# A change to a kernel

A Trainium2 kernel in raw Bass. Each change is traced through the code before it is run; then its result is given, and at the end why.

## The inputs

From the reference program:

~~~python
D_MODEL = 2048
BATCH = 1
SEQ = 256
DEPTH = 2
N_MEM = 256
HEAD_DIM = 128
N_MEM_HEADS = 4
MEM_W = N_MEM_HEADS * HEAD_DIM
MIX_W = D_MODEL - MEM_W
DN_HEADS = MIX_W // HEAD_DIM
DN_CHUNK = 64
CONV_W = 5
GM_GROUPS = MIX_W // HEAD_DIM
GM_CHUNK = 128
FFN_HIDDEN = 4 * D_MODEL
N_MIXERS = 2
N_DN_LAYERS = (DEPTH + 1) // 2
N_GM_LAYERS = DEPTH // 2
DN_IN = 4 * MIX_W + 4 * DN_HEADS + MEM_W
GM_IN = 2 * MIX_W + MEM_W
RMS_EPS = 1e-6
L2_EPS = 1e-6
kernel_name = "bidir_hybrid_deltanet_gmlp_memxattn"
_drawn_inputs = setup_inputs
def setup_inputs(seed: int = 0) -> dict:
    key = jax.random.key(seed)
    ks = jax.random.split(key, 24)
    f32 = jnp.float32
    nrm = lambda k, shape, scale: jax.random.normal(k, shape, f32) * scale
    gain = lambda k, shape: 1.0 + 0.05 * jax.random.normal(k, shape, f32)
    dt = jnp.exp(jax.random.uniform(ks[5], (N_DN_LAYERS, 2, DN_HEADS), f32)
                 * (np.log(0.1) - np.log(0.001)) + np.log(0.001))
    return {
        "x": nrm(ks[0], (BATCH, SEQ, D_MODEL), 1.0),
        "mem": nrm(ks[1], (BATCH, N_MEM, D_MODEL), 1.0),
        "mem_norm_g": gain(ks[2], (D_MODEL,)),
        "tok_norm_g": gain(ks[3], (DEPTH, D_MODEL)),
        "dn_w_in": nrm(ks[4], (N_DN_LAYERS, D_MODEL, DN_IN), D_MODEL ** -0.5),
        "dn_conv_w": nrm(ks[6], (N_DN_LAYERS, CONV_W, 3 * MIX_W), CONV_W ** -0.5),
        "dn_a_log": jnp.log(jax.random.uniform(ks[7], (N_DN_LAYERS, 2, DN_HEADS), f32, 1.0, 16.0)),
        "dn_dt_bias": dt + jnp.log(-jnp.expm1(-dt)),
        "dn_out_norm_g": gain(ks[8], (N_DN_LAYERS, HEAD_DIM)),
        "gm_w_in": nrm(ks[9], (N_GM_LAYERS, D_MODEL, GM_IN), D_MODEL ** -0.5),
        "gm_v_norm_g": gain(ks[10], (N_GM_LAYERS, MIX_W)),
        "gm_w_s": nrm(ks[11], (N_GM_LAYERS, GM_GROUPS, GM_CHUNK, GM_CHUNK), 0.5 * GM_CHUNK ** -0.5),
        "gm_b_s": gain(ks[12], (N_GM_LAYERS, GM_GROUPS, GM_CHUNK)),
        "mem_w_kv": nrm(ks[13], (DEPTH, D_MODEL, 2 * MEM_W), D_MODEL ** -0.5),
        "tok_w_out": nrm(ks[14], (DEPTH, MIX_W + MEM_W, D_MODEL), (MIX_W + MEM_W) ** -0.5),
        "ffn_norm_g": gain(ks[15], (DEPTH, D_MODEL)),
        "ffn_w1": nrm(ks[16], (DEPTH, D_MODEL, FFN_HIDDEN), D_MODEL ** -0.5),
        "ffn_w2": nrm(ks[17], (DEPTH, FFN_HIDDEN, D_MODEL), FFN_HIDDEN ** -0.5),
        "final_norm_g": gain(ks[18], (D_MODEL,)),
    }
def setup_inputs(seed=0):
    import zlib
    import numpy as np
    out = dict(_drawn_inputs(seed))
    spreads = {}
    factors = {'mem_norm_g': 8.0, 'gm_v_norm_g': 21.964, 'gm_b_s': 11.13, 'dn_out_norm_g': 3.748}
    for name, (base, spread) in spreads.items():
        noise = np.random.default_rng([zlib.crc32(name.encode()), seed]).standard_normal(out[name].shape)
        drawn = base * np.exp(spread * noise) if base else spread * noise
        out[name] = __import__('jax').numpy.asarray(drawn.astype(out[name].dtype))
    for name, factor in factors.items():
        out[name] = (out[name] * factor).astype(out[name].dtype)
    return out
~~~

## The kernel

This version passes the check below. Parts that the changes do not touch are left out, as marked.

~~~python
from contextlib import ExitStack
from itertools import chain
import numpy as np
import concourse.bass as bass
from concourse import mybir
F32 = mybir.dt.float32
F32R = mybir.dt.float32r
ACT = mybir.ActivationFunctionType
ALU = mybir.AluOpType
AX = mybir.AxisListType
P = 128
D = 2048
SEQ = 256
HD = 128
NH = 12
MIX = NH * HD
CONV = 5
HID = 8192
NB = 512
KT = D // P
SLABS = 8
STAGE = 22528
SLOTS = 8
EPS = 1e-6
LEVELS = (2, 4, 8, 16, 32, 64)
# ... lines 26 to 32 stand in the diff
    i = np.arange(P)
    upper = i[:, None] <= i[None, :]
    c = np.zeros((P, C_ALL), np.float32)
    c[:, C_ID:C_ID + P] = np.eye(P)
    c[:, C_UP:C_UP + P] = upper
    c[:, C_LO:C_LO + P] = upper.T
    c[:, C_BIGF:C_BIGF + P] = np.where(upper, 0.0, BIG)
    c[:, C_BIGB:C_BIGB + P] = np.where(upper.T, 0.0, BIG)
    first = (i[:, None] % 2 == 1) & (i[None, :] == i[:, None] - 1)
    c[:, C_M1L:C_M1L + P] = -first.astype(np.float32)
    c[:, C_M1T:C_M1T + P] = -first.T.astype(np.float32)
    c[:, C_ONE:C_ONE + P] = 1.0
    j = np.arange(HALF)
# ... lines 46 to 51 stand in the diff
R_FFN = (25, 60)
R_GM = 49
B_QM, B_DN, B_GM = 4, 5, 53
B_OUT = (17, 60)
B_FFN = (21, 64)
# ... lines 57 to 66 stand in the diff
A_DN2 = A_MIX0 + 4
A_MIX0B = A_DN2 + DN_AUX
A_FN0 = A_MIX0B + 2
A_FFN0 = A_FN0 + 8
A_TN1 = A_FFN0 + 32
A_WS = A_TN1 + 8
A_SG = A_WS + 3
A_ATT1 = A_SG + 6
A_MIX1 = A_ATT1 + 12
A_FN1 = A_MIX1 + 6
A_FFN1 = A_FN1 + 8
A_FFN = (A_FFN0, A_FFN1)
assert DN_AUX % 4 == 0
# ... lines 80 to 86 stand in the diff
N_SMALL = 93
def level_aux(l, direction, what):
    return DI + 6 * l + 2 * (l > 1) + {"Y": 0, "XT": 2, "XY": 4}[what] + direction
def encoder_trunk(nc, x, mem, consts, mem_norm_g, tok_norm_g, dn_w_in, dn_conv_w, dn_a_log, dn_dt_bias,
                  dn_out_norm_g, gm_w_in, gm_v_norm_g, gm_w_s, gm_b_s, mem_w_kv, tok_w_out, ffn_norm_g,
                  ffn_w1, ffn_w2, final_norm_g, out):
    ctx = ExitStack()
    sem_of = {}
    def sem(name):
        if name not in sem_of:
            sem_of[name] = ctx.enter_context(nc.semaphore(name))
        return sem_of[name]
    def sb(stack, name, shape, dt=F32):
        return stack.enter_context(nc.sbuf_tensor(name, shape, dt))
    with ctx:
        cst = sb(ctx, "cst", [P, C_ALL])
        dn = ExitStack()
        r1 = sb(dn, "r1", [P, 6192])
        tok = sb(dn, "tok", [P, 3, 2, NB])
        kqT = sb(dn, "kqT", [P, 2, 4, SEQ])
        Y = sb(dn, "Y", [P, 2, 8, P])
        attnT = sb(dn, "attnT", [P, 2, 2, 4, P])
        state_out = sb(dn, "state_out", [P, 2, 2, NB])
        pairY = sb(dn, "pairY", [P, 2, 4, P])
        gall = sb(dn, "gall", [P, 2 * G_ROWS, NH])
# ... lines 112 to 117 stand in the diff
        rs = sb(dn, "rs", [P, 3, 2, 4])
        before = ExitStack()
        wg_both = sb(before, "wg_both", [P, KT, 96], F32R)
        wg_hi, wg_lo = wg_both[:, :, 0:48], wg_both[:, :, 48:96]
        gate_T = sb(before, "gate_T", [P, SEQ])
        before.close()
        projections = sb(dn, "projections", [P, 3 * 2 * NB + 16])
        dn.close()
# ... lines 126 to 140 left out
        stage = sb(ctx, "stage", [P, STAGE])
        w_hi = sb(ctx, "w_hi", [P, SLOTS, NB], F32R)
# ... lines 143 to 162 left out
        zeros = sb(ctx, "zeros", [P, HALF])
        banks = [ctx.enter_context(nc.psum_tensor(f"pair{i}", [P, NB], F32)) for i in range(4)]
        aux = [ctx.enter_context(nc.psum_tensor(f"aux{i}", [P, NB], F32)) for i in range(4)]
# ... lines 166 to 168 left out
        ktok = Y[:].rearrange("p d (m h) i -> p d m (h i)", m=2)
# ... lines 170 to 176 left out
        NT = r1[:, 0:2048].rearrange("p (d m h i) -> p d m h i", d=2, m=2, h=4)
        XL = r1[:, 2048:4096].rearrange("p (d m h i) -> p d m h i", d=2, m=2, h=4)
        XoddT = r1[:, 4096:5120].rearrange("p (d c i) -> p d c i", d=2, c=4)
        XT0 = r1[:, 5120:6144].rearrange("p (m h i) -> p m h i", m=2, h=4)
        Xodd = r1[:, 5120:6144].rearrange("p (d x j) -> p d x j", d=2, x=8)
        Wmat = [XT0, XL[:, 1]]
# ... lines 183 to 190 stand in the diff
        kdec = [by_head(tok[:, 1, d]) for d in range(2)]
        v_tok = [by_head(tok[:, 2, m]) for m in range(2)]
        mem_tok = r1[:, 0:4096].rearrange("p (m d) -> p m d", m=2)
        junk_early = [attnT[:].rearrange("p a b h i -> p (a b h i)"), state_out[:].rearrange("p a b n -> p (a b n)")]
        early = dict(q=r1[:, 4096:5120].rearrange("p (m c) -> p m c", m=2),
                     qT=r1[:, 5120:6144].rearrange("p (h t) -> p h t", h=4),
# ... lines 197 to 202 left out
        ident = cst[:, C_ID:C_ID + P]
        ones = cst[:, C_ONE:C_ONE + P]
# ... lines 205 to 219 left out
        def drained(e, n, rounds=0):
            e.wait_ge(aux_drained[n % 4], rounds + (n // 4 + 2))
# ... lines 222 to 250 left out
        def _(sp):
# ... lines 252 to 277 left out
            sp.dma_start(cst[:, 0:P], consts[:, 0:P]).then_inc(sem("identity_loaded"), 16)
# ... lines 279 to 287 left out
            for half in range(2):
                cols = slice(half * (D // 2), (half + 1) * (D // 2))
# ... lines 290 to 301 left out
            sp.dma_start(cst[:, P:], consts[:, P:]).then_inc(sem("consts_loaded"), 16)
# ... lines 303 to 323 left out
            sp.dma_start(vgain[:], gm_v_norm_g[0:1].broadcast_to([P, MIX])).then_inc(sem("vgain_loaded"), 16)
# ... lines 325 to 329 left out
            sp.dma_start(final_gain, final_norm_g.rearrange("(a d) -> a d", a=1)
                         .broadcast_to([P, D])).then_inc(sem("final_gain_loaded"), 16)
# ... lines 332 to 339 left out
        def _(pe):
# ... lines 341 to 356 left out
            def proj_block(B, R, parity, fill=None, between=None):
                for s in range(SLABS):
                    if fill is not None:
                        drained(pe, fill[s])
# ... lines 361 to 363 left out
            def transposes(n, pieces, rounds=0):
                may_fill(pe, n, rounds)
                for col, src in pieces:
                    w = src.shape[0]
                    t = pe.transpose(aux[n % 4][0:src.shape[1], col:col + w], src, cst[0:w, C_ID:C_ID + w])
                t.then_inc(aux_filled[n % 4], 1)
# ... lines 370 to 372 left out
            def block_steps(B, R, fill=None):
                for s in range(SLABS):
                    if fill is not None:
                        drained(pe, fill[s])
# ... lines 377 to 412 left out
            def gates():
# ... lines 414 to 420 left out
                drained(pe, n)
# ... lines 422 to 426 left out
                pe.wait_ge(sem("consts_loaded"), 16)
                pe.wait_ge(sem("gate_steps"), 9)
                b = aux[n % 4]
                for m in range(2):
                    row = 2 * (G_G + m)
                    for d, c in ((0, C_UP), (1, C_LO)):
                        pe.matmul(b[:, m * 24 + d * 12:m * 24 + d * 12 + 12], cst[:, c:c + P],
                                  gall[:, row + d, :], start=True, stop=True)
                    mm = pe.matmul(b[:, 48 + m * 24:72 + m * 24], ones, gall[:, row:row + 2, :], start=True, stop=True)
                mm.then_inc(aux_filled[n % 4], 1)
                yield
            def attention(layer, n0, R):
# ... lines 439 to 444 left out
                for m in range(2):
                    for hp in range(2):
                        n = n0 + 2 + 2 * m + hp
                        drained(pe, n0 + hp)
# ... lines 449 to 460 left out
                for hp in range(2):
                    n = n0 + 10 + hp
                    drained(pe, n0 + 6 + 2 * hp)
                    drained(pe, n0 + 7 + 2 * hp)
# ... lines 465 to 472 left out
            def deltanet(g, base, rnd):
                bank = lambda n: aux[(base + n) % 4]
                fill = lambda n: may_fill(pe, base + n, rnd)
                have = lambda n: drained(pe, base + n, rnd)
                done = lambda mm, n: mm.then_inc(aux_filled[(base + n) % 4], 1)
                def product(n, lhs, rhs, width, mats, part=slice(0, P)):
                    fill(n)
                    for i in range(mats):
                        mm = pe.matmul(bank(n)[part, i * width:(i + 1) * width], lhs(i), rhs(i), start=True, stop=True)
                    done(mm, n)
                def by_tokens(X, n0):
                    pe.wait_ge(sem("silu_done"), g * 3 + (X + 1))
                    for m in range(2):
                        transposes(base + n0 + m,
                                   [(k * P, conv[X][:, k, m * P:(m + 1) * P]) for k in range(4)], rnd)
                for X in range(3):
                    for m in range(2):
                        pe.wait_ge(result_drained[m], g * 4 + (R_DN + X + 4))
# ... lines 491 to 496 stand in the diff
                yield
                by_tokens(1, DD + 2)
                yield
                yield
                for X in range(2):
                    for m in range(2):
                        have(DD + 2 * X + m)
                    for hp in range(2):
                        pair_transposes(base + DE + 2 * X + hp, tok[:, X], hp, rnd)
# ... lines 506 to 513 stand in the diff
                    have(DE + n)
                for m in range(2):
                    for hp in range(2):
                        n = DG + 2 * m + hp
                        fill(n)
                        for k in range(2):
                            hh = 2 * hp + k
                            mm = pe.matmul(bank(n)[:, k * 256:(k + 1) * 256], kqT[:, 1, hh, m * P:(m + 1) * P],
                                           kqT[:, 0:2, hh, m * P:(m + 1) * P], start=True, stop=True)
                        done(mm, n)
                yield
                yield
                for d in range(2):
                    for m in range(2):
# ... lines 528 to 533 stand in the diff
                    even = lambda c, d: XL[:, d, c // 2, 2 * (c % 2):2 * (c % 2) + 2, :].rearrange(
                        "p h (b two s) -> p h b two s", two=2, s=s)[:, :, :, 0, :]
                    for d in range(2):
                        pe.wait_ge(sem("odd_rows_ready"), g * 2 * len(LEVELS) + (2 * l + d + 1))
                        if l == 0:
                            if d == 0:
# ... lines 540 to 542 left out
                        else:
                            have(level_aux(l - 1, d, "XY"))
                        product(level_aux(l, d, "Y"), lambda c: two_of(NTodd, d, c), lambda c: even(c, d), P, 4)
                    for d in range(2):
                        pe.wait_ge(sem("odd_columns_ready"), g * 2 * len(LEVELS) + (2 * l + d + 1))
                        transposes(base + level_aux(l, d, "XT"),
                                   [(c * P, two_of(Xodd, d, c)) for c in range(4)], rnd)
                    yield
                    for d in range(2):
                        have(level_aux(l, d, "Y"))
                        have(level_aux(l, d, "XT"))
                        product(level_aux(l, d, "XY"), lambda c: XoddT[:, d, c, :], lambda c: pairY[:, d, c, :], P, 4)
                    if l == 1:
# ... lines 556 to 571 stand in the diff
                                lambda i: v_tok[d][:, 2 * hp + i, :], P, 2)
                yield
                for d in range(2):
                    have(DWV + 2 * d)
                    have(DWV + 2 * d + 1)
# ... lines 577 to 581 left out
                for X, n in ((1, DKS), (0, DQS)):
                    for d in range(2):
                        if X == 1:
                            have(DST + d)
                        product(n + d, lambda i: kqT[:, X, i, (1 - d) * P:(2 - d) * P], lambda i: S[:, d, i, :], P, 4)
                yield
                for d in range(2):
                    have(DKS + d)
                    product(DWR + d, lambda i: Wmat[d][:, 1 - d, i, :], lambda i: v_tok[1 - d][:, i, :], P, 4)
                yield
                for d in range(2):
                    have(DWR + d)
# ... lines 594 to 606 left out
            def projection_part(part, t, R):
                for n in range(4):
                    for j, p in enumerate(part):
                        if p < 6:
                            drained(pe, mix_fill[0][p])
                        else:
                            pe.wait_ge(sem("attention_split"), 1)
                        slab(t // 8, t % 8, R + n, (R + n) % 2, 2 * p, xT_hi, xT_lo, j == 0, j == len(part) - 1)
# ... lines 615 to 619 left out
            beside(deltanet(2, A_DN2, 0), projection_part(PART_A, 8 * B_OUT[0], R_OUT[0]), ALONE)
# ... lines 621 to 630 left out
            def ffn(layer, next_steps, next_fill=None):
                for half in range(2):
# ... lines 633 to 642 left out
                    def down(i, c, between):
                        for s in range(16):
                            if s == 4 and between is not None:
                                between()
                            drained(pe, A_FFN[layer] + s, half * 4)
# ... lines 648 to 659 left out
            def mixing():
# ... lines 661 to 665 left out
                for q in range(3):
                    drained(pe, A_WS + q)
# ... lines 668 to 685 left out
            def out_block(n):
                for s in range(SLABS):
                    if s < 6:
                        drained(pe, mix_fill[1][s])
# ... lines 690 to 705 left out
        def _(act):
            def split(B, s):
                for kt in (2 * s, 2 * s + 1):
                    slot = kt % SLOTS
                    act.wait_ge(landed[slot], B * 32 + 16 * (kt // SLOTS + 1))
                    act.activation(w_hi[:, slot], raw[:, slot], ACT.Copy).then_inc(hi_ready, 1)
# ... lines 712 to 733 left out
            def operand_hi(n, p, gain):
                filled(act, n)
                if gain is None:
                    act.activation(xT_hi[:, 2 * p:2 * p + 2, :], pair(n), ACT.Copy).then_inc(sem("xT_hi_ready"), 2)
# ... lines 738 to 757 left out
            drained(act, A_SMALL)
# ... lines 759 to 777 left out
            act.activation(wg_hi[:], wg, ACT.Copy).then_inc(sem("gate_hi"), 1)
# ... lines 779 to 827 left out
            def deltanet(g, base, rnd):
                fil = lambda n: filled(act, base + n, rnd)
                bank = lambda n: aux[(base + n) % 4]
                halves = lambda n: bank(n)[:].rearrange("p (k t) -> p k t", k=2)
                free = lambda ins, n: freed(ins, base + n)
# ... lines 833 to 835 left out
                def squares(X):
                    for m in range(2):
                        n = DD + 2 * X + m
                        fil(n)
                        act.activation(sq[:, 2 * X + m], bank(n)[:].rearrange("p (h i) -> p h i", h=4), ACT.Square
                                       ).then_inc(sem("head_squares"), 1)
                for X in range(3):
                    if X == 2:
                        fil(DA + 5)
                    for n in (2 * X, 2 * X + 1):
                        fil(DA + n)
                        c = 2 * (n % 2)
                        for k in range(2):
                            w = conv_w[:, bass.ds(g * 4 + (CONV // 2 * 36 + X * 12 + c + k), 1)]
                            act.activation(conv[X][:, c + k], halves(DA + n)[:, k], ACT.Copy, scale=w
                                           ).then_inc(sem("centre_tap"), 1)
                        free(act.activation(xpad[X][:, c:c + 2, 2:2 + SEQ], halves(DA + n), ACT.Copy), DA + n)
# ... lines 853 to 863 left out
                for X in range(2):
                    for hp in range(2):
                        n = DE + 2 * X + hp
                        fil(n)
                        free(act.activation(kqT[:, X, 2 * hp:2 * hp + 2, :], halves(n), ACT.Copy), n)
                yield
                for f in range(4):
                    drained(act, base + DF + f, rnd)
                    act.activation(NT[:, f // 2, f % 2], NT[:, f // 2, f % 2], ACT.Exp).then_inc(sem("decay_ready"), 1)
# ... lines 873 to 875 left out
                def odd_rows(s):
                    for d in range(2):
                        act.activation(NTodd[:, d].rearrange("p x (b s) -> p x b s", s=s),
                                       NT[:, d].rearrange("p m h (b two s) -> p (m h) b two s", two=2, s=s)[:, :, :, 1, :],
                                       ACT.Copy).then_inc(sem("odd_rows_ready"), 1)
                for m in range(2):
                    n = DH + 2 + m
# ... lines 883 to 893 stand in the diff
                        if l > 0:
                            drained(act, base + level_aux(l - 1, d, "XY"), rnd)
                        elif d == 0:
                            act.wait_ge(sem("x0_vector"), g * 2 + 2)
                        else:
                            act.wait_ge(sem("x0_pool"), g * 4 + 4)
                        act.activation(Xodd[:, d].rearrange("p x (b s) -> p x b s", s=s),
                                       XL[:, d].rearrange("p m h (b two s) -> p (m h) b two s", two=2, s=s)[:, :, :, 1, :],
                                       ACT.Copy).then_inc(sem("odd_columns_ready"), 1)
                    for d in range(2):
                        n = level_aux(l, d, "XT")
                        fil(n)
                        free(act.activation(XoddT[:, d].rearrange("p c i -> p (c i)"), bank(n)[:], ACT.Copy), n)
                    if l + 1 < len(LEVELS):
                        odd_rows(LEVELS[l + 1])
                    if l == 1:
                        silu(2)
                    yield
                    if l == 1:
                        for m in range(2):
# ... lines 914 to 925 stand in the diff
                    fil(DST + d)
                    free(act.activation(S[:, d], by_head(bank(DST + d)[:]), ACT.Copy), DST + d)
                yield
                yield
                yield
                for d in range(2):
                    drained(act, base + DO2 + d, rnd)
                for m in range(2):
                    act.activation(sq[:, m], by_head(o[:, m]), ACT.Square).then_inc(sem("out_squares"), 1)
# ... lines 935 to 960 left out
            act.activation(xT_hi[:, 12:16, :], moT[0], ACT.Copy).then_inc(sem("xT_hi_ready"), 4)
            beside(deltanet(2, A_DN2, 0), out_part(8 * B_OUT[0], 24), ALONE)
# ... lines 963 to 969 left out
            def hidden(layer, half, it, j):
                for q in range(2):
                    n = A_FFN[layer] + 2 * j + q
                    filled(act, n, half * 4 + it)
                    act.activation(hid_hi[:, bass.ds(it * 8 + (4 * j + 2 * q), 2), :], pair(n), ACT.Copy
# ... lines 975 to 1037 left out
            def out_split():
# ... lines 1039 to 1043 left out
                act.activation(xT_hi[:, 12:16, :], moT[1], ACT.Copy).then_inc(sem("xT_hi_ready"), 4)
# ... lines 1045 to 1060 left out
            for half in range(2):
                t = xn_late[:, 0, half * (D // 2):(half + 1) * (D // 2)]
                act.activation(t, t, ACT.Copy, scale=rstd[:, 0, 0:1]).then_inc(sem("output_ready0"), 1)
        @block.vector
        def _(dve):
# ... lines 1066 to 1094 left out
            def sum_squares(src, junk, m, k=0):
                dve.tensor_tensor_reduce(out=junk, in0=src, in1=src, scale=1.0, scalar=0.0, op0=ALU.mult,
                                         op1=ALU.add, accum_out=stat[:, k, m:m + 1]).then_inc(sem(f"squares_summed{m}"), 1)
# ... lines 1098 to 1113 left out
            def over(v, n):
                return v.unsqueeze(1).broadcast_to([P, n, v.shape[1]])
# ... lines 1116 to 1124 left out
            drained(dve, A_SMALL)
# ... lines 1126 to 1140 left out
            dve.tensor_tensor(wg_lo[:], wg, wg_hi[:].bitcast(F32), ALU.subtract).then_inc(sem("gate_weights_split"), 1)
# ... lines 1142 to 1147 left out
            def gates():
# ... lines 1149 to 1153 left out
                freed(dve.tensor_tensor(gate_T[0:96, :], gate_T[0:96, :], aux[n % 4][0:96, SEQ:], ALU.add), n)
# ... lines 1155 to 1158 left out
                for m in range(2):
                    dve.tensor_scalar(gt[:, m], aux[n % 4][:, m * 96:m * 96 + 48], rstd[:, 0, m:m + 1], None, ALU.mult
                                      ).then_inc(sem("gate_scaled"), 1)
                dve.wait_ge(sem("gate_scaled"), 2)
                for m in range(2):
                    e = dve.scalar_tensor_tensor(out=gt[:, m], in0=aux[n % 4][:, m * 96 + 48:m * 96 + 96],
                                                 scalar=rstd[:, 0, m:m + 1], in1=gt[:, m], op0=ALU.mult, op1=ALU.add)
# ... lines 1166 to 1168 left out
                drained(dve, n)
                dve.wait_ge(sem("gate_rows_loaded"), 32)
                dve.tensor_tensor(gtmp[:, 0], gt[:, :, 0:24], over(rows24[:, 1], 2), ALU.add).then_inc(steps, 1)
                dve.wait_ge(steps, 1)
                dve.tensor_scalar(gtmp[:, 1], gtmp[:, 0], -1.0, None, ALU.mult).then_inc(steps, 1)
# ... lines 1174 to 1179 left out
                dve.tensor_tensor(gtmp[:, 0], gtmp[:, 0], gtmp[:, 4], ALU.add).then_inc(steps, 1)
                dve.wait_ge(steps, 5)
                dve.tensor_tensor(gtmp[:, 0], gtmp[:, 0], over(rows24[:, 0], 2), ALU.mult).then_inc(steps, 1)
                dve.wait_ge(steps, 6)
                gm = lambda a: gall[:, 2 * a:2 * a + 4, :].rearrange("p (m d) h -> p m (d h)", m=2)
                dve.tensor_scalar(gm(G_G), gtmp[:, 0], -1.0, None, ALU.mult).then_inc(steps, 1)
                dve.tensor_scalar(gtmp[:, 3], gtmp[:, 3], 1.0, None, ALU.add).then_inc(steps, 1)
# ... lines 1187 to 1192 left out
                drained(dve, n)
                dve.tensor_copy(gm(G_GC), gx[:, 0:48].rearrange("p (m c) -> p m c", m=2)).then_inc(steps, 1)
                dve.tensor_tensor(gtmp[:, 0].rearrange("p m c -> p (m c)"), gx[:, 48:96], gx[:, 0:48], ALU.subtract
# ... lines 1196 to 1198 left out
                dve.tensor_scalar(gm(G_NEG), gm(G_EGC), -1.0, None, ALU.mult).then_inc(steps, 1)
                yield
            def attention(layer, n0):
                prob = buffers[layer]["prob"]
                yield
                for j in range(4):
# ... lines 1205 to 1209 left out
                    dve.tensor_scalar(nmax[:, 2 * j:2 * j + 2], amax[:, 2 * j:2 * j + 2], -(HD ** -0.5), None, ALU.mult
# ... lines 1211 to 1213 left out
                for j in range(4):
                    drained(dve, n0 + 2 + j)
                dve.reciprocal(arec[:], asum[:]).then_inc(sem("sum_inverse"), 1)
                dve.wait_ge(sem("sum_inverse"), layer + 1)
                for j in range(4):
                    t = prob[:, j // 2, 2 * (j % 2):2 * (j % 2) + 2, :]
                    dve.tensor_tensor(t, t, arec[:, 2 * j:2 * j + 2].unsqueeze(2).broadcast_to([P, 2, SEQ]), ALU.mult
# ... lines 1221 to 1225 left out
            def deltanet(g, base, rnd):
                fil = lambda n: filled(dve, base + n, rnd)
                have = lambda n: drained(dve, base + n, rnd)
                bank = lambda n: aux[(base + n) % 4]
                heads = lambda n: by_head(bank(n)[:])
                free = lambda ins, n: freed(ins, base + n)
                beta = lambda m, d, hh: gs[:, 2 * (G_BETA + m) + d, hh:hh + 1]
                taps = sem("conv_tap")
                def convolve(X, *steps):
                    for i in steps:
                        tap = (0, 1, 3, 4)[i]
                        if i == 0:
                            have(DA + 2 * X)
                            have(DA + 2 * X + 1)
                        for c in range(4):
                            w = conv_w[:, bass.ds(g * 4 + (tap * 36 + X * 12 + c), 1)]
                            if i > 0:
                                dve.wait_ge(taps, g * 48 + (16 * X + 4 * (i - 1) + c + 1))
                            dve.scalar_tensor_tensor(out=conv[X][:, c], in0=xpad[X][:, c, tap:tap + SEQ], scalar=w,
                                                     in1=conv[X][:, c], op0=ALU.mult, op1=ALU.add).then_inc(taps, 1)
                def square_sums(X):
                    for m in range(2):
                        dve.wait_ge(sem("head_squares"), g * 4 + (2 * X + m + 1))
                        dve.tensor_reduce(ss[:, X, m], sq[:, 2 * X + m], AX.X, ALU.add).then_inc(sem("head_sums"), 1)
                    f = float(HD) if X == 0 else 1.0
                    dve.wait_ge(sem("head_sums"), g * 6 + (3 * X + 2))
                    dve.tensor_scalar(ss[:, X], ss[:, X], f, f * EPS, ALU.mult, ALU.add).then_inc(sem("head_sums"), 1)
                def normalise(X):
                    for m in range(2):
# ... lines 1255 to 1260 stand in the diff
                convolve(0, 2, 3)
                yield
                convolve(1, 0, 1)
                yield
# ... lines 1265 to 1276 stand in the diff
                yield
                convolve(2, 1)
# ... lines 1279 to 1286 stand in the diff
                for m in range(2):
                    for hp in range(2):
                        n = DG + 2 * m + hp
                        fil(n)
                        view = bank(n)[:].rearrange("p (k two i) -> p k two i", k=2, two=2)
                        for d in range(2):
                            dve.tensor_tensor(attnT[:, d, m, 2 * hp:2 * hp + 2, :], view[:, :, 0, :],
                                              NT[:, d, m, 2 * hp:2 * hp + 2, :], ALU.mult).then_inc(sem("attn_ready"), 1)
                        dve.wait_ge(sem("attn_ready"), g * 8 + (2 * (2 * m + hp) + 2))
                        for d in range(2):
                            for k in range(2):
                                hh = 2 * hp + k
                                e = dve.scalar_tensor_tensor(out=NT[:, d, m, hh, :], in0=view[:, k, 1, :],
                                                             scalar=beta(m, d, hh), in1=NT[:, d, m, hh, :],
                                                             op0=ALU.mult, op1=ALU.mult)
                                if (d, k) != (1, 1):
                                    e.then_inc(sem("n_part"), 1)
                        free(e, n)
                yield
                yield
                for m in range(2):
                    n = DH + m
                    fil(n)
# ... lines 1310 to 1315 stand in the diff
                    for d in range(2):
                        n = level_aux(l, d, "Y")
                        fil(n)
                        for side in range(2):
                            part = slice(side * HALF, (side + 1) * HALF)
                            e = dve.tensor_tensor(pairY[part, d, :, part], heads(n)[part, :, part],
                                                  mask[part].unsqueeze(1).broadcast_to([HALF, 4, HALF]), ALU.mult)
                            if side == 0:
                                e.then_inc(sem("y_half"), 1)
                        free(e, n)
                    if l == 0:
                        convolve(2, 2)
                    yield
                    for d in range(2):
                        n = level_aux(l, d, "XY")
                        fil(n)
                        t = XL[:, d].rearrange("p m h (b two s) -> p (m h) b two s", two=2, s=s)[:, :, :, 0, :]
                        free(dve.tensor_tensor(t, t, bank(n)[:].rearrange("p (x b s) -> p x b s", x=8, s=s),
                                               ALU.subtract), n)
                    if l == 0:
                        convolve(2, 3)
                    yield
                yield
                def new_values(d, m, n, heads_of=slice(0, 4)):
                    fil(n)
                    k = heads_of.stop - heads_of.start
                    b = gs[:, 2 * (G_BETA + m) + d, heads_of].unsqueeze(2).broadcast_to([P, k, P])
                    free(dve.tensor_tensor(v_new[d][:, heads_of], heads(n)[:, 0:k], b, ALU.mult), n)
                for d in range(2):
                    for hp in range(2):
                        new_values(d, d, DWV + 2 * d + hp, slice(2 * hp, 2 * hp + 2))
                yield
                for d in range(2):
                    fil(DO1 + d)
                    free(dve.tensor_copy(o[:, d], bank(DO1 + d)[:]), DO1 + d)
                yield
                for n, kind in ((DKS, G_NEG), (DQS, G_EGC)):
                    for d in range(2):
                        m = 1 - d
                        fil(n + d)
                        if n == DQS:
                            have(DO1 + m)
                        dst = v_tok[m] if n == DKS else by_head(o[:, m])
                        for i in range(4):
                            e = dve.scalar_tensor_tensor(out=dst[:, i], in0=heads(n + d)[:, i],
                                                         scalar=gs[:, 2 * (kind + m) + d, i:i + 1],
                                                         in1=dst[:, i], op0=ALU.mult, op1=ALU.add)
                            if i < 3:
                                e.then_inc(sem("head_part"), 1)
                        free(e, n + d)
# ... lines 1366 to 1369 left out
                for d in range(2):
                    m = 1 - d
                    fil(DO2 + d)
                    have(DQS + d)
                    free(dve.tensor_tensor(o[:, m], o[:, m], bank(DO2 + d)[:], ALU.add), DO2 + d)
                for m in range(2):
                    dve.wait_ge(sem("out_squares"), g * 2 + (m + 1))
                    dve.tensor_reduce(ss[:, 2, m], sq[:, m], AX.X, ALU.add).then_inc(sem("out_sums"), 1)
                dve.wait_ge(sem("out_sums"), g * 3 + 2)
                dve.tensor_scalar(ss[:, 2], ss[:, 2], 1.0 / HD, EPS, ALU.mult, ALU.add).then_inc(sem("out_sums"), 1)
                yield
                dve.wait_ge(sem("out_rstd"), g + 1)
                for m in range(2):
                    om = by_head(o[:, m])
                    dve.tensor_tensor(om, om, rows(rs[:, 2, m], P), ALU.mult).then_inc(sem("out_normed"), 1)
                for m in range(2):
                    dve.wait_ge(result_drained[m], g * 4 + (R_DN + 3))
                for m in range(2):
                    dve.wait_ge(sem("out_normed"), g * 2 + (m + 1))
                    t = mix[:, m, bass.ds(g * NB, NB)]
                    dve.tensor_tensor(t, o[:, m], t, ALU.mult).then_inc(sem("mixed"), 1)
# ... lines 1391 to 1403 left out
            def out_part(part, t, R):
                for n in range(4):
                    for j in range(len(part)):
                        split((t + 2) // 8, (t + 2) % 8)
                        if j == len(part) - 1:
                            slab_done(dve, t)
                            for m in range(2):
                                v = h[:, m, n * NB:(n + 1) * NB]
                                free_result(dve.tensor_tensor(v, v, banks[2 * ((R + n) % 2) + m][:], ALU.add), m)
# ... lines 1413 to 1417 left out
            dve.tensor_tensor(xT_lo[:, 12:16, :], moT[0], xT_hi[:, 12:16, :].bitcast(F32), ALU.subtract
                              ).then_inc(sem("attention_split"), 1)
            beside(deltanet(2, A_DN2, 0), out_part(PART_A, 8 * B_OUT[0], R_OUT[0]), ALONE)
# ... lines 1421 to 1489 left out
            def mixing():
# ... lines 1491 to 1494 left out
                for m in range(2):
                    dve.scalar_tensor_tensor(out=vg[:, m], in0=vg[:, m], scalar=rstd[:, 1, m:m + 1], in1=vgain[:],
                                             op0=ALU.mult, op1=ALU.mult).then_inc(sem("v_normalised"), 1)
                    yield
                for m in range(2):
                    for q in range(3):
# ... lines 1501 to 1503 left out
                        freed(dve.tensor_tensor(by_head(mix[:, m, q * NB:(q + 1) * NB]), by_head(aux[n % 4][:]),
                                                rows(bias, P), ALU.add), n)
                    yield
            def gate(b):
                for m in range(2):
                    dve.wait_ge(result_drained[m], R_GM + 4 + b + 3)
                for m in range(2):
                    if b == 0:
                        for q in range(3):
                            drained(dve, A_SG + 3 * m + q)
                    t = mix[:, m, b * NB:(b + 1) * NB]
                    dve.tensor_tensor(t, t, ug[:, m, b * NB:(b + 1) * NB], ALU.mult).then_inc(sem("gated"), 1)
# ... lines 1516 to 1519 left out
            def out_split():
                for step, pairs in enumerate(MIX_REFILL):
                    if step == 1:
                        gate(1)
                    if step == 8:
                        gate(2)
                        dve.wait_ge(sem("xT_hi_ready"), 92)
                        dve.tensor_tensor(xT_lo[:, 12:16, :], moT[1], xT_hi[:, 12:16, :].bitcast(F32), ALU.subtract
# ... lines 1528 to 1544 left out
            dve.tensor_reduce(stat[:, 0], parts[:], AX.X, ALU.add).then_inc(sem("final_sums"), 1)
            dve.wait_ge(sem("gained"), 8)
            norm_known(dve, N_FINAL)
            for half in range(2):
                t = xn_late[:, 1, half * (D // 2):(half + 1) * (D // 2)]
                dve.tensor_scalar(t, t, rstd[:, 0, 1:2], None, ALU.mult).then_inc(sem("output_ready1"), 1)
        @block.gpsimd
        def _(pool):
            def inverse_root(dst, src, width, mult, eps, name, first):
                pool.tensor_scalar(dst, src, mult, eps, ALU.mult, ALU.add).then_inc(sem(name), 1)
                pool.wait_ge(sem(name), first + 1)
# ... lines 1556 to 1562 left out
            pool.memset(zeros[:], 0.0).then_inc(sem("filled_constants"), 1)
# ... lines 1564 to 1568 left out
            pool.wait_ge(sem("gate_exps"), 6)
            for hp in range(2):
                drained(pool, A_ATT0 + 10 + hp)
            def deltanet(g, base, rnd):
                fil = lambda n: filled(pool, base + n, rnd)
                have = lambda n: drained(pool, base + n, rnd)
# ... lines 1575 to 1594 stand in the diff
                    pool.tensor_tensor(v_pad[:, :, c:c + 2], z, z, ALU.add).then_inc(sem("v_padded"), 1)
                for X in range(2):
                    pool.wait_ge(sem("head_sums"), g * 6 + (3 * X + 3))
                    pool.tensor_tensor(flat(rs[:, X]), flat(ss[:, X]), neg_half[:], ALU.pow).then_inc(sem("head_rstd"), 1)
                for m in range(2):
                    have(DG + 2 * m)
                    have(DG + 2 * m + 1)
                    dst = XL[:, 1, m]
                    pool.tensor_tensor(dst, NT[:, 1, m], over(cst[:, C_M1L:C_M1L + P]), ALU.mult).then_inc(sem("x0_pool"), 1)
                    pool.wait_ge(sem("x0_pool"), g * 4 + (2 * m + 1))
                    pool.tensor_tensor(dst, dst, over(ident), ALU.add).then_inc(sem("x0_pool"), 1)
                for d in range(2):
                    pool.tensor_tensor(kdec[d], kdec[d], heads(gs[:, 2 * (G_EKD + d) + d, :]), ALU.mult
                                       ).then_inc(sem("kdec_done"), 1)
# ... lines 1609 to 1614 stand in the diff
            def square_hidden(layer, half, it, j):
                for m in range(2):
                    pool.wait_ge(result_drained[m], half * 12 + it * 2 + (R_FFN[layer] + j + 3))
                t = relu[:, j].rearrange("p m n -> p (m n)")
                pool.tensor_tensor(t, t, t, ALU.mult).then_inc(sem("squared"), 1)
            def ffn(layer):
# ... lines 1621 to 1635 left out
def kernel(**inputs):
# ... lines 1637 to 1645 left out
    args["consts"] = nc.dram_tensor("in_consts", (P, C_ALL), F32, kind="ExternalInput").ap()
# ... lines 1647 to 1650 left out
~~~

## The check

Each version is built for the chip and then run in the instruction-level simulator with its race detector on. The run must end, and the outputs must be finite and agree with the reference within bounds. A version can fail by a data race, a semaphore race, a deadlock, NaN or inf, wrong values, a read of memory that it has not written, or a refusal by the build. The simulator fills memory that was never written with NaN and refuses most reads of bytes that still belong to an earlier tile.

## Change 1, to the kernel above

~~~diff
--- before.py
+++ after.py
@@ -26,7 +26,9 @@
 HALF = P // 2
 BIG = 1e30
 C_ID, C_UP, C_LO, C_BIGF, C_BIGB, C_M1L, C_M1T, C_ONE, C_LEV = (0, 128, 256, 384, 512, 640, 768, 896, 1024)
-C_ALL = C_LEV + len(LEVELS) * HALF
+C_DH = C_LEV + len(LEVELS) * HALF
+C_DF = C_DH + 4
+C_ALL = C_DF + 4
 G_G, G_GC, G_EGC, G_EKD, G_BETA, G_NEG = 0, 2, 4, 6, 8, 10
 G_ROWS = 12
 def shape_constants():
@@ -46,6 +48,11 @@
     for n, s in enumerate(LEVELS):
         ok = (i[:, None] % HALF) // s == j[None, :] // s
         c[:, C_LEV + n * HALF:C_LEV + (n + 1) * HALF] = ok
+    for first in (0, 32):
+        for r in range(16):
+            m, d, hh = r // 8, r // 4 % 2, r % 4
+            c[first + r, C_DH + hh] = 1.0
+            c[first + r, C_DF + 2 * d + m] = 1.0
     return c
 R_KV, R_QM, R_DN = 0, 4, 5
 R_OUT = (17, 56)
@@ -57,10 +64,10 @@
 PART_A = (0, 1, 2, 3, 6, 7)
 PART_B = (4, 5)
 A_SMALL, A_MEMN, A_KT, A_XN, A_GATE, A_ATT0, A_DN = 0, 2, 10, 14, 22, 25, 37
-DA, DD, DE, DF, DG, DH, DI = 0, 6, 10, 14, 18, 22, 26
+DA, DGC, DD, DE, DF, DG, DH, DI = 0, 6, 7, 11, 15, 19, 23, 27
 DV = DI + 12
 DFT = DI + 6 * len(LEVELS) + 2
-DWV = DFT + 4
+DWV = DFT + 3
 DST, DO1, DKS, DQS, DWR, DO2 = DWV + 4, DWV + 6, DWV + 8, DWV + 10, DWV + 12, DWV + 14
 DN_AUX = DO2 + 2
 A_MIX0 = A_DN + 2 * DN_AUX
@@ -80,7 +87,7 @@
 REFILL = ((), (0,), (1,), (2,), (3,), (4,), (5,), (), (), (6, 7))
 REFILL_OUT = ((), (), (0,), (1,), (2,), (3,), (), (4,), (5,), (6, 7))
 REFILL_FIRST = ((2,), (3,), (4,), (5,), (6,), (7,))
-ALONE = range(15, 24)
+ALONE = range(16, 25)
 MIX_REFILL = ((), (0,), (1,), (2,), (3,), (), (), (), (), (4,), (5,))
 N_MEM, N_X, N_FFN0, N_TOK1, N_V, N_FFN1, N_FINAL = range(7)
 GN_MEM, GN_TOK, GN_FFN, GN_OUT, GN_BS = 0, 16, 48, 80, 81
@@ -112,6 +119,7 @@
         gs = sb(dn, "gs", [P, 2 * G_ROWS, 4])
         gx = sb(dn, "gx", [P, 96])
         gt = sb(dn, "gt", [P, 2, 48])
+        gc_wide = sb(dn, "gc_wide", [P, P])
         gtmp = sb(dn, "gtmp", [P, 5, 2, 24])
         rows24 = sb(dn, "rows24", [P, 2, 24])
         ss = sb(dn, "ss", [P, 3, 2, 4])
@@ -183,8 +191,8 @@
         S = state_out[:, 0].rearrange("p d (h i) -> p d h i", h=4)
         o = state_out[:, 1]
         NTodd = Y[:, 0].rearrange("p (d x) i -> p d (x i)", d=2).rearrange("p d (x i) -> p d x i", x=8)
-        g_up = Y[:].rearrange("p d (b h) i -> p (d b) h i", b=2)
-        g_big = state_out[:].rearrange("p a b (h i) -> p (a b) h i", h=4)
+        gc_rows = Y[:, 1, 0:4, :]
+        gc_minus = Y[:, 1, 4:8, :]
         sq = attnT[:].rearrange("p a b h i -> p (a b) h i")
         by_head = lambda t: t.rearrange("p (h i) -> p h i", h=4)
         v_new = [by_head(tok[:, 0, d]) for d in range(2)]
@@ -491,6 +499,8 @@
                     for hp in range(2):
                         pair_transposes(base + DA + 2 * X + hp, proj[:, X], hp, rnd)
                     yield
+                pe.wait_ge(sem("gate_columns"), g * 2 + 2)
+                transposes(base + DGC, [(0, gc_wide[:])], rnd)
                 by_tokens(0, DD)
                 yield
                 yield
@@ -506,8 +516,8 @@
                 yield
                 for f in range(4):
                     fill(DF + f)
-                    pe.wait_ge(sem("decay_operands"), g * 8 + (2 * f + 1))
-                    done(pe.matmul(bank(DF + f)[:], ones, g_up[:, f].rearrange("p h i -> p (h i)"),
+                    have(DGC)
+                    done(pe.matmul(bank(DF + f)[:], gc_minus[:, f, :], gc_rows.rearrange("p h i -> p (h i)"),
                                    start=True, stop=True), DF + f)
                 yield
                 for n in range(4):
@@ -528,6 +538,7 @@
                         have(DG + 2 * m)
                         have(DG + 2 * m + 1)
                         transposes(base + DH + 2 * d + m, [(k * P, NT[:, d, m, k, :]) for k in range(4)], rnd)
+                yield
                 yield
                 two_of = lambda t, d, c: t[:, d, 2 * c:2 * c + 2, :].rearrange("p x j -> p (x j)")
                 for l, s in enumerate(LEVELS):
@@ -556,16 +567,15 @@
                         by_tokens(2, DV)
                     yield
                 have(level_aux(len(LEVELS) - 1, 0, "XY"))
-                for m in range(2):
-                    for hp in range(2):
-                        transposes(base + DFT + 2 * m + hp,
-                                   [(k * P, XL[:, 0, m, 2 * hp + k, :]) for k in range(2)], rnd)
+                transposes(base + DFT, [(k * P, XL[:, 0, 0, k, :]) for k in range(4)], rnd)
+                for hp in range(2):
+                    transposes(base + DFT + 1 + hp, [(k * P, XL[:, 0, 1, 2 * hp + k, :]) for k in range(2)], rnd)
+                for m in range(2):
+                    have(DV + m)
                 yield
                 have(level_aux(len(LEVELS) - 1, 1, "XY"))
-                for n in range(4):
+                for n in range(3):
                     have(DFT + n)
-                for m in range(2):
-                    have(DV + m)
                 for d in range(2):
                     for hp in range(2):
                         product(DWV + 2 * d + hp, lambda i: Wmat[d][:, d, 2 * hp + i, :],
@@ -883,11 +893,12 @@
                     fil(n)
                     act.wait_ge(sem("x0_pool"), g * 4 + (2 * m + 1))
                     free(act.activation(NT[:, 1, m].rearrange("p h i -> p (h i)"), bank(n)[:], ACT.Copy), n)
-                for m in range(2):
-                    drained(act, base + DG + 2 * m, rnd)
-                    drained(act, base + DG + 2 * m + 1, rnd)
+                for n in range(4):
+                    drained(act, base + DG + n, rnd)
+                for m in range(2):
                     drained(act, base + DH + 2 + m, rnd)
                 odd_rows(LEVELS[0])
+                yield
                 yield
                 for l, s in enumerate(LEVELS):
                     for d in range(2):
@@ -914,12 +925,13 @@
                             fil(DV + m)
                             free(act.activation(tok[:, 2, m], bank(DV + m)[:], ACT.Copy), DV + m)
                     yield
-                for m in range(2):
-                    for hp in range(2):
-                        n = DFT + 2 * m + hp
-                        fil(n)
-                        free(act.activation(XT0[:, m, 2 * hp:2 * hp + 2, :],
-                                            bank(n)[:, 0:2 * P].rearrange("p (h i) -> p h i", h=2), ACT.Copy), n)
+                fil(DFT)
+                free(act.activation(XT0[:, 0], by_head(bank(DFT)[:]), ACT.Copy), DFT)
+                for hp in range(2):
+                    n = DFT + 1 + hp
+                    fil(n)
+                    free(act.activation(XT0[:, 1, 2 * hp:2 * hp + 2, :],
+                                        bank(n)[:, 0:2 * P].rearrange("p (h i) -> p h i", h=2), ACT.Copy), n)
                 yield
                 yield
                 for d in range(2):
@@ -1255,6 +1267,13 @@
                         n = DD + 2 * X + m
                         dve.wait_ge(sem("head_rstd"), g * 2 + (X + 1))
                         free(dve.tensor_tensor(by_head(tok[:, X, m]), heads(n), rows(rs[:, X, m], P), ALU.mult), n)
+                def decay_rows():
+                    fil(DGC)
+                    spread = lambda part: bank(DGC)[part, 0:P].unsqueeze(1).broadcast_to([16, 4, P])
+                    wide = lambda c, part: cst[part, c:c + 4].unsqueeze(2).broadcast_to([16, 4, P])
+                    top, low = slice(0, 16), slice(32, 48)
+                    dve.tensor_tensor(gc_rows[top], spread(top), wide(C_DH, top), ALU.mult).then_inc(sem("decay_half"), 1)
+                    free(dve.tensor_tensor(gc_minus[low], spread(low), wide(C_DF, low), ALU.mult), DGC)
                 dve.wait_ge(sem("padded"), g * 2 + 2)
                 convolve(0, 0, 1)
                 yield
@@ -1265,12 +1284,13 @@
                 convolve(1, 2)
                 square_sums(0)
                 yield
+                convolve(1, 3)
                 normalise(0)
-                convolve(1, 3)
                 yield
                 dve.wait_ge(sem("v_padded"), g * 2 + 2)
                 convolve(2, 0)
                 yield
+                decay_rows()
                 square_sums(1)
                 yield
                 normalise(1)
@@ -1279,8 +1299,8 @@
                 yield
                 for f in range(4):
                     fil(DF + f)
-                    dve.wait_ge(sem("decay_operands"), g * 8 + (2 * f + 2))
-                    free(dve.tensor_tensor(NT[:, f // 2, f % 2], heads(DF + f), g_big[:, f], ALU.subtract), DF + f)
+                    c = (C_BIGF, C_BIGB)[f // 2]
+                    free(dve.tensor_tensor(NT[:, f // 2, f % 2], heads(DF + f), over(cst[:, c:c + P], 4), ALU.subtract), DF + f)
                 yield
                 dve.wait_ge(sem("decay_ready"), g * 4 + 4)
                 dve.wait_ge(sem("head_sums"), g * 6 + 6)
@@ -1310,6 +1330,7 @@
                     free(dve.tensor_tensor(XL[:, 0, m], heads(n), over(cst[:, C_M1L:C_M1L + P], 4), ALU.mult), n)
                     have(n)
                     dve.tensor_tensor(XL[:, 0, m], XL[:, 0, m], over(ident, 4), ALU.add).then_inc(sem("x0_vector"), 1)
+                yield
                 yield
                 for l, s in enumerate(LEVELS):
                     mask = cst[:, C_LEV + l * HALF:C_LEV + (l + 1) * HALF]
@@ -1575,20 +1596,13 @@
                 heads = lambda v: v.unsqueeze(2).broadcast_to([P, 4, P])
                 over = lambda v: v.unsqueeze(1).broadcast_to([P, 4, P])
                 flat = lambda t: t.rearrange("p m h -> p (m h)")
-                def decay_operands(f):
-                    d, m = f // 2, f % 2
-                    c = (C_UP, C_LO)[d]
-                    pool.tensor_tensor(g_up[:, f], over(cst[:, c:c + P]), heads(gs[:, 2 * (G_G + m) + d, :]), ALU.mult
-                                       ).then_inc(sem("decay_operands"), 1)
-                    c = (C_BIGF, C_BIGB)[d]
-                    pool.tensor_tensor(g_big[:, f], over(cst[:, c:c + P]), heads(gs[:, 2 * (G_GC + m) + d, :]), ALU.add
-                                       ).then_inc(sem("decay_operands"), 1)
                 for c in (0, 2 + SEQ):
                     pool.memset(qk_pad[:, :, :, c:c + 2], 0.0).then_inc(sem("padded"), 1)
                 pool.tensor_copy(gs[:], gall[:, :, bass.ds(g * 4, 4)]).then_inc(sem("group_gates"), 1)
                 pool.wait_ge(sem("group_gates"), g + 1)
-                for f in range(4):
-                    decay_operands(f)
+                gc = gs[:, 2 * G_GC:2 * G_GC + 4, :].rearrange("p r h -> p (r h)")
+                pool.tensor_tensor(gc_wide[:, 0:16], gc, zeros[:, 0:16], ALU.add).then_inc(sem("gate_columns"), 1)
+                pool.tensor_tensor(gc_wide[:, 32:48], zeros[:, 0:16], gc, ALU.subtract).then_inc(sem("gate_columns"), 1)
                 have(DA + 5)
                 z = zeros[:, 0:2].unsqueeze(1).broadcast_to([P, 4, 2])
                 for c in (0, 2 + SEQ):
@@ -1609,6 +1623,14 @@
                 pool.wait_ge(sem("out_sums"), g * 3 + 3)
                 pool.tensor_tensor(flat(rs[:, 2]), flat(ss[:, 2]), neg_half[:], ALU.pow).then_inc(sem("out_rstd"), 1)
                 pool.wait_ge(sem("mixed"), g * 2 + 2)
+            pool.memset(gc_wide[:], 0.0).then_inc(sem("gate_rows_cleared"), 1)
+            pool.memset(Y[:, 1], 0.0).then_inc(sem("gate_rows_cleared"), 1)
+            pool.wait_ge(sem("consts_loaded"), 16)
+            pool.wait_ge(sem("gate_rows_cleared"), 2)
+            wide = lambda c: cst[:, c:c + 4].unsqueeze(2).broadcast_to([P, 4, P])
+            pool.tensor_copy(gc_rows[32:48], wide(C_DH)[32:48]).then_inc(sem("gate_rows_cleared"), 1)
+            pool.tensor_copy(gc_minus[0:16], wide(C_DF)[0:16]).then_inc(sem("gate_rows_cleared"), 1)
+            pool.wait_ge(sem("gate_rows_cleared"), 4)
             with pool.Fori(0, 2) as g:
                 deltanet(g, A_DN, g * (DN_AUX // 4))
             deltanet(2, A_DN2, 0)
~~~

### Trace

1. The diff, hunk by hunk.
- Constants: `C_DH`, `C_DF`, four columns each. `shape_constants` fills partitions 0–15 and 32–47.
- Aux numbers: new `DGC = 6`; `DD`…`DI` move up by one; `DFT` drops to three fills. `ALONE` becomes 16..24.
- Buffers: `gc_wide` [128,128]; `gc_rows`, `gc_minus` replace `g_up`, `g_big` and live in `Y[:, 1]`.
- PE: a DGC transpose, new DF operands, one extra `yield`, a three-bank DFT, `have(DV + m)` earlier.
- ACT: regrouped waits, one `yield`, a three-part XT0 evacuation.
- DVE: `decay_rows`, `convolve(1, 3)` before `normalise(0)`, a mask subtract from `cst`, one `yield`.
- Pool: `decay_operands` replaced by two `gate_columns` operations; a preamble clears and seeds `gc_wide` and `Y[:, 1]`.

2. Is the algebra equal? `gs[:, 4:8, :]` has row 2m+d, so column r = 8m+4d+hh, which matches `m, d, hh = r // 8, r // 4 % 2, r % 4`. After the transpose, partition r holds gc_r and partition 32+r holds −gc_r. The DF product is Σ_r DF[r,f]·gc_r[i]·DH[r,h] − Σ_r gc_r[p]·DF[r,f]·DH[r,h]. One r survives per (f,h), giving gc[i] − gc[p]. Formerly ones·(mask·g) gave gc[i], and g_big was BIG + gc[p]. Subtracting `C_BIGF` or `C_BIGB` gives the same value, with f = 2d+m selecting the mask by `f // 2`. Algebra equal.

3. Does a contraction row hold NaN? DF contracts all 128 partitions. `pool.memset(Y[:, 1], 0.0)` covers both halves. The static ones go to `gc_rows[32:48]` and `gc_minus[0:16]`, while DVE writes `gc_rows[0:16]` and `gc_minus[32:48]`. All else is zero. `gc_wide` is also cleared in full before columns 0–15 and 32–47 are written, so the transpose reads only written bytes.

4. Do the static ones survive three groups? The printed aliases of Y are `ktok` and `NTodd = Y[:, 0]`. `ktok` spans Y, but nothing in the printed deltanet uses it. NTodd touches only `Y[:, 0]`. Lines 170–176 are left out and are not guessed at. The static half is unharmed in the printed lines.

5. Is the preamble ordered? The memset follows `drained(pool, A_ATT0 + 10 + hp)`, the place from which the old g_up writes began. The copies wait on `gate_rows_cleared` 2, and the group starts after 4. Then `gate_columns` → PE wait g·2+2 → DGC fill → `fil(DGC)` on DVE → `free` → `have(DGC)` on PE. That chain orders the clear, the constants (pool waits `consts_loaded`) and `gs` before DVE reads them. For g = 0, 1, 2 the wait values are 2, 4, 6, against two increments a group, and only pool increments. The DMA `cst[:, P:]` includes the new columns.

6. Does `have(DGC)` cover the first `decay_rows` operation, whose `decay_half` nobody waits for? The second operation frees the bank. The Trainium skill's ScalarE, VectorE and GpSimd queue description is strict FIFO, and the Vector page says the next operation does not start until the pipe empties, with the exception of instructions that are not held. Here the second starts in quadrant 1 after quadrant 0, so both its input and its output change quadrant: by the held rule it starts only after the first has finished. The order is therefore firm.

7. Cross-group reuse: pool rewrites `gc_wide` in group 1 after waiting `mixed` 2, far behind the DGC transpose. DVE rewrites gc_rows after its own `fil(DF + f)` of the group before. `gc_wide` belongs to `dn` before `before` opens, so wg_both and gate_T do not share it.

8. Aux ring: is each fill's predecessor drained? DGC 6 needs 2 (ACT). DD 7–10 need 3, 4, 5, 6. DE 11–14 need DD 7–10; DF 15–18 need DE; DG 19–22 need DF; DH 23–26 need DG. DI = 27 keeps its relation to DH. DFT = 27+38 = 65, and 65, 66, 67 need 61, 62 (XT, ACT) and 63 (XY d0, waited for). DWV = 68 needs 64, whose XY PE waits for; 69–71 need the three DFTs. DST = 72 and DN_AUX = 84, as before (64+4 = 68), still divisible by 4.

9. Could DD+3 = 10 deadlock on DGC? PE's `by_tokens(1, DD + 2)` is step 6. DVE's steps: 3 square_sums(0), 4 convolve(1, 3) and normalise(0), 5 convolve(2, 0), 6 `decay_rows` then square_sums(1). `decay_rows` needs only the DGC fill from PE step 3, and precedes the square_sums(1) that needs ACT's squares of DD+3. Normalise(0) needs `head_rstd`, for which pool needs DA+5 and the `head_sums` of step 3. No cycle appears. Had `decay_rows` followed square_sums(1), the ring would have closed.

10. Do the engines still step alike? PE, ACT and DVE each gain one `yield` between DH and the levels, and `ALONE` moves by one. The body of `beside` is left out; the printed counts move together.

11. Which orders went with `decay_operands`? DVE's reads of `gs` (beta in DG) now hang on the DGC chain. S is fully written by ACT at DST and o by DVE at DO1, so nothing needs state_out's former contents. ACT's odd_rows still waits for all four DG drains and both DH drains before reading NT.

12. Is XT0 safe over Xodd? ACT writes `XT0[:, 0]` after `fil(DFT)`. PE issues DFT after its last Xodd transposes, and matmuls complete in program order by the TensorE page. Four 128-column transposes fill 512 columns, exactly one bank. DWV waits for three DFT drains, and `have(DV + m)` still precedes the v_tok reads.

13. Legality: no pool operand is in PSUM. The DVE operations in `decay_rows` take one PSUM input, start at 0 or 32 and write fp32 SBUF. Shapes [16,4,128] agree; the matmul is [128,128] by [128,512].

14. Space: `gc_wide` adds 512 B and `cst` 32 B per partition; the total and the overlay allocations of lines 126–140 are not shown. The shift moves `projections` and smaller buffers against later overlays, which stays a residual risk.

15. Weighing: no fault was found. The riskiest new access is PE's read of the half-static, half-rewritten `Y[:, 1]`, closed by `have(DGC)` after pool's `gate_rows_cleared` wait of 4. The forecast is a pass, with left-out aliases and overlays the main doubt.

Verdict before the run: it passes the check (chance of passing: 80 in 100).

### Result

The version read memory that it had not written, or went out of bounds.

~~~text
RuntimeError: Attempt to read data for sbuf tensor w_hi (id: 38) accessed memory that's potentially conflicting with
  - projections (line 107, 
~~~

## Trying a fix

The message says that a read through `w_hi` touches bytes that conflict with `projections`; the rest is cut. Step 14 left this risk open. Counted per partition in fp32 elements, the `dn` tensors, with `before` closed ahead of `projections`, came to 22480. `STAGE` is 22528, and `w_hi` is allocated directly after `stage`, which likely overlays the `dn` range. That left 48 elements. The added line `gc_wide`, `[P, P]`, makes 22608, so the last 80 elements of `projections` lie in `w_hi`. A repair that leaves `STAGE` as it is has to bring `dn` back to 22528. Only columns 0–15 and 32–47 carry values and only partitions below 48 of the transpose are read, so 48 columns suffice. A larger `STAGE` would draw on an unprinted total. Allocated after `projections`, the tensor also leaves every older offset as it was.

~~~diff
--- before.py
+++ after.py
@@ -120,5 +120,4 @@
         gx = sb(dn, "gx", [P, 96])
         gt = sb(dn, "gt", [P, 2, 48])
-        gc_wide = sb(dn, "gc_wide", [P, P])
         gtmp = sb(dn, "gtmp", [P, 5, 2, 24])
         rows24 = sb(dn, "rows24", [P, 2, 24])
@@ -131,4 +130,5 @@
         before.close()
         projections = sb(dn, "projections", [P, 3 * 2 * NB + 16])
+        gc_wide = sb(dn, "gc_wide", [P, 48])
         dn.close()
         late = ExitStack()
~~~

The `dn` tensors now total 22480 + 48 = 22528 elements, exactly `STAGE`, so none should reach `w_hi`. The transpose yields [48, 128], and `decay_rows` reads only partitions 0–15 and 32–47 of it. The fit has no slack: coarser padding of `ss` and `rs` would still spill. A left-out overlay of the last 48 elements, or a later fault hidden by this one, remains possible. These risks are moderate, and a pass is more likely than not. Chance of passing: 77 in 100.

The patched version passed the check.

The pass confirms that a `dn` total of 22528 words fits. It does not separate the 48-column width from the move behind `projections`, and the patched version was not run on a chip. The patch cures the fault and keeps the whole change. It gives up the 48 spare words, so any further `dn` tensor that raises the peak spills again, and it leaves columns 48–127, which held only zeros, out of the transpose.

## Why change 1 failed

The rule, from the code and the run: tensors of a stack that is closed and then overlaid by a fixed-size buffer must end within it where the buffer allocated next stays live. Before the change the `dn` stack ended 48 words short of `STAGE`. The growth of `cst` by 8 words moves both alike and cancels.

A chip would likely be harmed too, though this is not run and the views of `projections` stand in omitted lines: ACT rewrites `w_hi[:, slot]` for streamed weights while the DeltaNet groups use `projections`, so columns 0–79 of slot 0 and the tail of `projections` overwrite each other.

The trace in hindsight. Step 14 went wrong: "the total and the overlay allocations of lines 126–140 are not shown." The total that mattered is printed. Every `dn` allocation, `dn.close()`, `STAGE` and `w_hi` can be read. Only the reuse of the released space by `stage` rests on omitted lines, and the nearly exact fit before the change suggests it.

The step correctly gave 512 B for `gc_wide` and named `projections` and later overlays as a residual risk, but it never compared those 512 B with the 192 B that the overlay had spare.

On placement, step 7 checked only that `wg_both` and `gate_T` do not share `gc_wide`; what the shift pushed out at the far end went unvisited. Step 15 then declared that no fault was found. The aux counts of step 8 (DFT 65, DWV 68, DN_AUX 84) recount correctly.

To carry over. When a tensor is added to a stack that is closed and overlaid by a fixed-size buffer, sum the stack at its peak in words against that buffer's constant and name the live tensor that begins where it ends.
